# A change to a kernel

A Trainium2 kernel in raw Bass. Each change is traced through the code before it is run; then its result is given, and at the end why.

## The inputs

From the reference program:

~~~python
D_MODEL = 1024
BATCH = 1
SEQ = 512
DEPTH = 2
CHUNK = 64
Q_BLOCK = 128
N_MIXERS = 2
N_CONV_LAYERS = (DEPTH + 1) // 2
N_ATTN_LAYERS = DEPTH // 2
CONV_WIDTH = 31
N_HEADS = 8
HEAD_DIM = D_MODEL // N_HEADS // 2
V_DIM = 2 * HEAD_DIM
N_GROUPS = 4
EXPERTS_PER_GROUP = 8
N_EXPERTS = N_GROUPS * EXPERTS_PER_GROUP
TOP_K = 2
D_EXPERT = D_MODEL // 2
ROW_BLOCK = 256
EPS = 1e-6
kernel_name = "hybrid_conv_diffattn_hmoe"
_drawn_inputs = setup_inputs
def setup_inputs(seed: int = 0) -> dict:
    key = jax.random.key(seed)
    ks = iter(jax.random.split(key, 32))
    f32 = jnp.float32
    def nrm(shape, scale):
        return jax.random.normal(next(ks), shape, f32) * scale
    def gain(shape):
        return 1.0 + nrm(shape, 0.02)
    D, NC, NA = D_MODEL, N_CONV_LAYERS, N_ATTN_LAYERS
    return {
        "x": nrm((BATCH, SEQ, D), 1.0),
        "norm1_g": gain((DEPTH, D)),
        "norm2_g": gain((DEPTH, D)),
        "conv_w_in": nrm((NC, D, 2 * D), D ** -0.5),
        "conv_b_in": nrm((NC, 2 * D), 0.02),
        "conv_dw": nrm((NC, CONV_WIDTH, D), CONV_WIDTH ** -0.5),
        "conv_dw_b": nrm((NC, D), 0.02),
        "conv_ln_g": gain((NC, D)),
        "conv_ln_b": nrm((NC, D), 0.02),
        "conv_w_out": nrm((NC, D, D), D ** -0.5),
        "conv_b_out": nrm((NC, D), 0.02),
        "attn_w_qkv": nrm((NA, D, 3 * D), D ** -0.5),
        "attn_q_g": gain((NA, HEAD_DIM)),
        "attn_k_g": gain((NA, HEAD_DIM)),
        "attn_lq1": nrm((NA, HEAD_DIM), 0.1),
        "attn_lk1": nrm((NA, HEAD_DIM), 0.1),
        "attn_lq2": nrm((NA, HEAD_DIM), 0.1),
        "attn_lk2": nrm((NA, HEAD_DIM), 0.1),
        "attn_subln_g": gain((NA, V_DIM)),
        "attn_w_o": nrm((NA, D, D), D ** -0.5),
        "moe_w_grp": nrm((DEPTH, D, N_GROUPS), D ** -0.5),
        "moe_b_grp": nrm((DEPTH, N_GROUPS), 0.01),
        "moe_w_exp": nrm((DEPTH, D, N_EXPERTS), D ** -0.5),
        "moe_b_exp": nrm((DEPTH, N_EXPERTS), 0.01),
        "moe_w1": nrm((DEPTH, N_EXPERTS, D, D_EXPERT), D ** -0.5),
        "moe_w3": nrm((DEPTH, N_EXPERTS, D, D_EXPERT), D ** -0.5),
        "moe_w2": nrm((DEPTH, N_EXPERTS, D_EXPERT, D), D_EXPERT ** -0.5),
    }
def setup_inputs(seed=0):
    import zlib
    import numpy as np
    out = dict(_drawn_inputs(seed))
    spreads = {}
    factors = {'attn_q_g': 4.045,
     'attn_k_g': 3.078,
     'attn_lq1': 5.234,
     'attn_subln_g': 2.832,
     'moe_b_grp': 8.0,
     'moe_b_exp': 3.95}
    for name, (base, spread) in spreads.items():
        noise = np.random.default_rng([zlib.crc32(name.encode()), seed]).standard_normal(out[name].shape)
        drawn = base * np.exp(spread * noise) if base else spread * noise
        out[name] = __import__('jax').numpy.asarray(drawn.astype(out[name].dtype))
    for name, factor in factors.items():
        out[name] = (out[name] * factor).astype(out[name].dtype)
    return out
~~~

## The kernel

This version passes the check below. Parts that the changes do not touch are left out, as marked.

~~~python
import math
from contextlib import ExitStack
import concourse.bass as bass
from concourse import mybir
F32 = mybir.dt.float32
F16 = mybir.dt.float16
BF16 = mybir.dt.bfloat16
I32 = mybir.dt.int32
ALU = mybir.AluOpType
ACT = mybir.ActivationFunctionType
AX = mybir.AxisListType
P = 128
D = 1024
T = 512
NT = T // P
NC = D // P
# ... lines 17 to 25 left out
EXPERTS = GROUPS * PER_GROUP
D_EXPERT = 512
ROUTES = GROUPS + EXPERTS
SLOTS = 64
ASSIGN = 2 * T
OVER = (ASSIGN - 1) // (SLOTS + 1)
TILES = EXPERTS + OVER
STEPS = T // SLOTS - 1
RING = 6
UNIT = 4096
BIG = 3.0e38
# ... lines 37 to 43 stand in the diff
def trunk(nc, x, norm1_g, norm2_g, conv_w_in, conv_b_in, conv_dw, conv_dw_b, conv_ln_g, conv_ln_b,
          conv_w_out, conv_b_out, attn_w_qkv, attn_q_g, attn_k_g, attn_lq1, attn_lk1, attn_lq2,
          attn_lk2, attn_subln_g, attn_w_o, moe_w_grp, moe_b_grp, moe_w_exp, moe_b_exp, moe_w1,
          moe_w3, moe_w2, out):
    ctx = ExitStack()
    def sb(name, shape, dt=F32):
        return ctx.enter_context(nc.sbuf_tensor(name, shape, dt))
    def sem(name):
        return ctx.enter_context(nc.semaphore(name))
    with ctx:
        x_res = sb("x_res", [P, NT, D])
        hT = sb("hT", [P, NC, T])
        ring = sb("ring", [P, RING, UNIT])
        area1 = sb("area1", [P, UNIT])
        area2 = sb("area2", [P, UNIT])
        area3 = sb("area3", [P, UNIT])
        scratch = sb("scratch", [P, 5632])
# ... lines 61 to 64 left out
        iota_tile = sb("iota_tile", [P, TILES])
# ... lines 66 to 73 left out
        ones16 = sb("ones16", [P, P], F16)
        before16 = sb("before16", [P, P], F16)
        norm_g = sb("norm_g", [P, 2 * LAYERS, NC])
        w_route = sb("w_route", [P, LAYERS, NC, ROUTES])
        b_route = sb("b_route", [1, LAYERS, ROUTES])
        chan = sb("chan", [P, NC, TAPS + 5])
# ... lines 80 to 84 left out
        gain_sb = sb("gain_sb", [P, LAYERS, NC])
        ctl = sb("ctl", [1, 1 + OVER], I32)
        rows_in = sb("rows_in", [P, TILES], I32)
        rows_out = sb("rows_out", [P, TILES], I32)
        at_in = sb("at_in", [P, 2], I32)
        at_out = sb("at_out", [P, 2], I32)
        banks2 = [ctx.enter_context(nc.psum_tensor(f"banks{2 * i}_{2 * i + 1}", [P, 2, 512], F32)) for i in range(4)]
        bank = [banks2[i // 2][:, i % 2, :] for i in range(8)]
        xn_dram = [nc.dram_tensor(f"xn_dram{l}", [2 * T, D // 2], F32, kind="Internal").ap() for l in range(LAYERS)]
        y_dram = [nc.dram_tensor(f"y_dram{l}", [2 * ASSIGN, D // 2], F32, kind="Internal").ap() for l in range(LAYERS)]
        def small_at(a, n=1):
            return small[:, a:a + n]
        ssq, std, rstd = small_at(0, NT), small_at(4, NT), small_at(8, NT)
# ... lines 98 to 103 stand in the diff
        ssq_done, std_done, xn_done = sem("ssq_done"), sem("std_done"), sem("xn_done")
        xt_ready, xt_taken = sem("xt_ready"), sem("xt_taken")
        x_done = sem("x_done")
        chan_ready, chan_taken = sem("chan_ready"), sem("chan_taken")
        glu_ready, gate_done, u_done = sem("glu_ready"), sem("gate_done"), sem("u_done")
        tap_made, tap_added, conv_done, sq_done = sem("tap_made"), sem("tap_added"), sem("conv_done"), sem("sq_done")
        stats_ready, ln_var, ln_std, ln_x, ln_done = sem("stats_ready"), sem("ln_var"), sem("ln_std"), sem("ln_x"), sem("ln_done")
        mix_ready = sem("mix_ready")
        xn_stored, logits_ready, exp_in, exp_done = sem("xn_stored"), sem("logits_ready"), sem("exp_in"), sem("exp_done")
        picks_done, ranks_ready, hot_done, lists_ready, lists_done = (
            sem("picks_done"), sem("ranks_ready"), sem("hot_done"), sem("lists_ready"), sem("lists_done"))
        qk_ready, qk_sq, qk_ss, qk_root, qk_rec, qk_rs_ready, qk_scaled, qk_done = (
            sem("qk_ready"), sem("qk_sq"), sem("qk_ss"), sem("qk_root"), sem("qk_rec"), sem("qk_rs_ready"),
            sem("qk_scaled"), sem("qk_done"))
        v_ready, v_done = sem("v_ready"), sem("v_done")
        s_ready, m_done, p_done, a_done = sem("s_ready"), sem("m_done"), sem("p_done"), sem("a_done")
        aT_ready, aT_done, o_ready, o_done, o_sq = sem("aT_ready"), sem("aT_done"), sem("o_ready"), sem("o_done"), sem("o_sq")
        on_std, on_done, oT_ready, oT_done = sem("on_std"), sem("on_done"), sem("oT_ready"), sem("oT_done")
        lam_sum, lam_exp = sem("lam_sum"), sem("lam_exp")
        names = ("xT_ready", "xT_taken", "up_ready", "silu_done", "h_done", "hid_ready", "hid_taken", "y_ready", "y_taken")
        main = [{n: sem(f"{n}_main{l}") for n in names} for l in range(LAYERS)]
        over = [{n: sem(f"{n}_over{l}") for n in names} for l in range(LAYERS)]
        xe_loaded = [[sem(f"xe_loaded{l}_{s}") for s in range(2)] for l in range(LAYERS)]
        y_stored = [[sem(f"y_stored{l}_{s}") for s in range(2)] for l in range(LAYERS)]
        over_xe = [sem(f"over_xe{l}") for l in range(LAYERS)]
        over_y = [sem(f"over_y{l}") for l in range(LAYERS)]
        over_w = [sem(f"over_w{l}") for l in range(LAYERS)]
        over_w2 = [sem(f"over_w2{l}") for l in range(LAYERS)]
        at_copied = [sem(f"at_copied{l}") for l in range(LAYERS)]
        at_copied_over = [sem(f"at_copied_over{l}") for l in range(LAYERS)]
        moe_over = sem("moe_over")
        waits_alone = sem("waits_alone")
        y_loaded = [sem(f"y_loaded{t}") for t in range(NT)]
        out_stored = sem("out_stored")
        def alone(eng):
            eng.sem_inc(waits_alone, 1)
        block = ctx.enter_context(nc.Block())
        def unit(n):
            return ring[:, n % RING, :]
        def loaded(eng, n):
            eng.wait_ge(unit_loaded[n % RING], 32 * (n // RING + 1))
        def cols_dram(w, c0, width=512):
            v = w[:, c0:c0 + width].rearrange("(h p j) n -> h p j n", h=2, j=4)
            return [v[h] for h in range(2)]
# ... lines 148 to 150 left out
        def w_chunks(n):
            return unit(n).rearrange("p (c n) -> p c n", c=NC)
        xn = area1[:].rearrange("p (t f) -> p t f", t=NT)
        sq_ct = area1[:].rearrange("p (c t) -> p c t", c=NC)
        uT = area2[:].rearrange("p (c t) -> p c t", c=NC)
        chan_rows = area3[0:TAPS + 5, 0:D]
        b_out = area3[0:1, 3072:3072 + D]
        PAD = TAPS - 1
        u_buf = [scratch[:, b * (T + PAD):(b + 1) * (T + PAD)] for b in range(2)]
        base = 2 * (T + PAD)
        sg = [scratch[:, base + b * T:base + (b + 1) * T] for b in range(2)]
        tap = [scratch[:, base + (2 + b) * T:base + (3 + b) * T] for b in range(TAP_BUFS)]
        pacc = [scratch[:, base + (5 + b) * T:base + (6 + b) * T] for b in range(2)]
        acc2 = scratch[:, base + 7 * T:base + 8 * T]
        ln_mu = area3[:, 1024:1024 + T]
        ln_r = area3[:, 1024 + T:1024 + 2 * T]
        ln_t = area3[:, 1024 + 2 * T:1024 + 3 * T]
        xe = [scratch[:, s * 512:(s + 1) * 512] for s in range(2)]
        xeT = [scratch[:, 1024 + s * 512:1536 + s * 512].rearrange("p (j h k) -> p j h k", j=4, h=2) for s in range(2)]
        s_sb = [scratch[:, 2048 + s * 512:2560 + s * 512] for s in range(2)]
# ... lines 171 to 176 stand in the diff
        tmp = r2(384, NT * EXPERTS).rearrange("p (t e) -> p t e", t=NT)
        pick = [r2(512 + 128 * k, 128).rearrange("p (t e) -> p t e", t=NT) for k in range(2)]
        both = r2(768, 64).bitcast(F16).rearrange("p (t e) -> p t e", t=NT)
        rank = r2(896, 128).rearrange("p (t e) -> p t e", t=NT)
        count = r2(1024, EXPERTS)
# ... lines 182 to 189 left out
        v4 = lambda k: r2(1440 + NT * k, NT)
        v8 = lambda k: r2(1504 + 2 * NT * k, 2 * NT)
        over_cmp = r2(1600, OVER * EXPERTS)
        over_e = r2(2080, OVER + 1)
        list_f = r2(2100, TILES)
# ... lines 195 to 202 stand in the diff
        vh = [r.rearrange("p (b f) -> p b f", b=NT) for r in ring3[4:6]]
        oh = [r.rearrange("p (b f) -> p b f", b=NT) for r in ring3[6:8]]
        oT = area2[:].rearrange("p (h t) -> p h t", h=HEADS)
        qk_sqb = [area1[:, c * T:(c + 1) * T] for c in range(2)]
        qk_rs_wide = [area1[:, (4 + c) * T:(5 + c) * T] for c in range(2)]
        qk_g_sb = [area1[:, (2 + c) * T:(3 + c) * T] for c in range(2)]
        p_sb = [scratch[:, b * 1024:(b + 1) * 1024].rearrange("p (c k) -> p c k", c=2) for b in range(3)]
        a_sb = [scratch[:, 3072 + b * 512:3584 + b * 512] for b in range(2)]
        aT = [scratch[:, 4096 + b * 512:4608 + b * 512] for b in range(2)]
        junk = scratch[:, 4608:5632]
# ... lines 213 to 218 left out
        mx = scratch[:, 5120:5120 + 64].rearrange("p (i c) -> p i c", c=2)
        ps = scratch[:, 5184:5184 + 64].rearrange("p (i c) -> p i c", c=2)
        r1c = scratch[:, 5248:5248 + 32]
        o_ssq = scratch[:, 5280:5280 + 32]
        o_std = scratch[:, 5312:5312 + 32]
        o_r = scratch[:, 5344:5344 + 32]
        o_rn = scratch[:, 5376:5376 + 32]
        o_junk = scratch[:, 5408:5408 + P]
        qk_std = scratch[:, 5536:5536 + 4 * NT]
        qk_rs = scratch[:, 5552:5552 + 4 * NT]
# ... lines 229 to 236 left out
        def _(sp):
            def load_unit(dst, halves, done):
                for h in range(2):
                    sp.dma_start(dst[h], halves[h]).then_inc(done, 16)
            def chunk_halves(u):
                return [u[:, h * UNIT // 2:(h + 1) * UNIT // 2].rearrange("p (c n) -> p c n", c=4) for h in range(2)]
            def flat_halves(u):
                return [u[:, h * UNIT // 2:(h + 1) * UNIT // 2] for h in range(2)]
            def mix_unit(n, src):
                load_unit(chunk_halves(unit(n)), src, unit_loaded[n % RING])
            def moe_weights(l, freed, meanwhile):
                n0 = FIRST[l] + MIX_UNITS[l]
                w1v = moe_w1[l].rearrange("e (h p j) n -> e h p (j n)", h=2, j=4)
                w3v = moe_w3[l].rearrange("e (h p j) n -> e h p (j n)", h=2, j=4)
# ... lines 251 to 267 stand in the diff
                    e = sp.value_load(ctl[0:1, bass.ds(j + 1, 1)], min_val=0, max_val=EXPERTS - 1)
                    for k, w in enumerate(expert_units(e)):
                        load_unit(flat_halves(unit(n0 + MOE_UNITS + k)), w, over_w[l] if k < 2 else over_w2[l])
                with sp.If(n_over > 0):
                    sp.wait_ge(main[l]["y_ready"], EXPERTS - 1)
                    over_tile(0)
                meanwhile()
                with sp.If(n_over > 1):
                    with sp.Fori(1, n_over) as j:
                        sp.wait_ge(over[l]["y_ready"], j)
                        alone(sp)
                        over_tile(j)
            w_in, w_out = conv_w_in[0], conv_w_out[0]
            for t in range(NT):
                sp.dma_start(x_res[:, t, :], x[0, t * P:(t + 1) * P, :]).then_inc(x_loaded[t], 16)
                if t == 0:
                    sp.dma_start(norm_g[:, 0, :], norm1_g[0].rearrange("(h p j) -> p h j", h=2, j=4)).then_inc(gain_loaded, 16)
            mix_unit(0, cols_dram(w_in, 0))
            mix_unit(1, cols_dram(w_in, D))
            sp.dma_start(chan_rows[0:TAPS, :], conv_dw[0]).then_inc(params_loaded, 16)
            for r, vec in enumerate((conv_dw_b, conv_ln_g, conv_ln_b)):
                sp.dma_start(chan_rows[TAPS + r:TAPS + r + 1, :], vec).then_inc(params_loaded, 16)
            sp.dma_start(chan_rows[TAPS + 3:TAPS + 5, :], conv_b_in[0].rearrange("(r n) -> r n", r=2)).then_inc(params_loaded, 16)
            sp.dma_start(b_out, conv_b_out).then_inc(params_loaded, 16)
            mix_unit(2, cols_dram(w_in, 512))
            mix_unit(3, cols_dram(w_in, D + 512))
            for n in range(2):
                mix_unit(4 + n, rows_dram(w_out, n * 512))
            for n, g in ((1, norm2_g[0]), (2, norm1_g[1]), (3, norm2_g[1])):
                sp.dma_start(norm_g[:, n, :], g.rearrange("(h p j) -> p h j", h=2, j=4)).then_inc(route_loaded, 16)
            for s, (lo, vec) in enumerate(((0, attn_q_g), (64, attn_q_g), (0, attn_k_g), (64, attn_k_g))):
                sp.dma_start(qk_g[lo:lo + 64, s // 2:s // 2 + 1], vec[0].rearrange("(p o) -> p o", o=1)).then_inc(route_loaded, 16)
            sp.dma_start(sub_g[:], attn_subln_g[0].rearrange("(p o) -> p o", o=1)).then_inc(route_loaded, 16)
            for s, vec in enumerate((attn_lq1, attn_lk1, attn_lq2, attn_lk2)):
                sp.dma_start(lam_in[:, s, :], vec.to_broadcast([P, HEAD_DIM])).then_inc(route_loaded, 16)
            for l in range(LAYERS):
                for h in range(2):
                    rows = lambda w: w[l].rearrange("(h p j) n -> p h j n", h=2, j=4)[:, h]
                    sp.dma_start(w_route[:, l, 4 * h:4 * h + 4, 0:GROUPS], rows(moe_w_grp)).then_inc(route_loaded, 16)
                    sp.dma_start(w_route[:, l, 4 * h:4 * h + 4, GROUPS:ROUTES], rows(moe_w_exp)).then_inc(route_loaded, 16)
                sp.dma_start(b_route[:, l, 0:GROUPS], moe_b_grp[l:l + 1, :]).then_inc(route_loaded, 16)
                sp.dma_start(b_route[:, l, GROUPS:ROUTES], moe_b_exp[l:l + 1, :]).then_inc(route_loaded, 16)
            n0 = FIRST[1]
# ... lines 311 to 326 stand in the diff
            moe_weights(1, [(v_ready, 4), (qk_ready, 15), (qk_ready, 16), (v_ready, 8)] + [(mix_ready, 16)] * 2,
                        lambda: None)
            for t in range(NT):
                sp.wait_ge(x_done, 12 + t + 1)
                sp.dma_start(out[0, t * P:(t + 1) * P, :], x_res[:, t, :]).then_inc(out_stored, 16)
            sp.wait_ge(out_stored, 16 * NT)
        @block.gpsimd
        def _(pool):
# ... lines 335 to 354 left out
            link(g.iota(iota_tile[:], [[1, TILES]], base=0, channel_multiplier=0, allow_small_or_imprecise_dtypes=True))
# ... lines 356 to 366 left out
            for ct in range(NC):
# ... lines 368 to 373 left out
            def moe_rows(l):
                m, o = main[l], over[l]
                def gather(s, e, wait_at):
                    g.tensor_copy(at_in[:, s:s + 1], rows_in[:, bass.ds(e, 1)]).then_inc(at_copied[l], 1)
                    pool.wait_ge(at_copied[l], wait_at)
                    alone(pool)
                    g.indirect_dma_start(out=xe[s], out_offset=None, in_=xn_dram[l][:, :],
                                         in_offset=bass.IndirectOffsetOnAxis(ap=at_in[:, s:s + 1], axis=0),
                                         bounds_check=2 * T - 1, oob_is_err=False).then_inc(xe_loaded[l][s], 16)
                def scatter(s, e, wait_at):
                    g.tensor_copy(at_out[:, s:s + 1], rows_out[:, bass.ds(e, 1)]).then_inc(at_copied[l], 1)
                    pool.wait_ge(at_copied[l], wait_at)
                    pool.wait_ge(m["y_taken"], e + 1)
                    alone(pool)
                    g.indirect_dma_start(out=y_dram[l][:, :],
                                         out_offset=bass.IndirectOffsetOnAxis(ap=at_out[:, s:s + 1], axis=0),
                                         in_=y_sb[s], in_offset=None,
                                         bounds_check=2 * ASSIGN - 1, oob_is_err=False).then_inc(y_stored[l][s], 16)
                pool.wait_ge(lists_done, l + 1)
                pool.wait_ge(xn_stored, 16 * NT * (l + 1))
                for s in range(2):
                    link(g.memset(xe[s], 0.0))
# ... lines 396 to 425 stand in the diff
        @block.scalar
        def _(act):
            a = nc.scalar
            linked = [0]
            def link(ins):
# ... lines 431 to 447 left out
            def gate(ct):
                act.wait_ge(glu_ready, ct + 1)
# ... lines 450 to 452 left out
            for ct in range(NC):
# ... lines 454 to 456 left out
                for w in range(POOL_TAPS):
# ... lines 458 to 461 left out
                    a.activation(dst, u_buf[ct % 2][:, w:w + T], ACT.Copy, scale=chan[:, ct, w:w + 1]).then_inc(tap_made, 1)
                    if w == POOL_TAPS // 2 and ct + 1 < NC:
# ... lines 464 to 466 left out
            squares(NC - 1)
            act.wait_ge(ln_var, 1)
            a.activation(ln_r, ln_t, ACT.Sqrt, bias=eps[:]).then_inc(ln_std, 1)
            for ct in range(NC):
# ... lines 471 to 473 left out
            def route(l):
                n = N_MOE[l]
                for t in range(NT):
                    norm_stats(n, t)
                    act.wait_ge(xn_done, 4 * n + t + 1)
                    act.dma_start(xn_dram[l][2 * t * P:2 * (t + 1) * P, :].rearrange("(p h) f -> p h f", h=2),
                                  xn[:, t, :].rearrange("p (h f) -> p h f", h=2)).then_inc(xn_stored, 16)
# ... lines 481 to 484 left out
            def silu_of(sems, s, e1):
                act.wait_ge(sems["up_ready"], e1)
                a.activation(s_sb[s][SLOTS:P, :], bank[2 + s][0:SLOTS, :], ACT.Silu).then_inc(sems["silu_done"], 1)
            def take_y(sems, s, e1):
                act.wait_ge(sems["y_ready"], e1)
# ... lines 490 to 506 stand in the diff
                for s in range(2):
                    act.wait_ge(y_stored[l][s], 16 * (EXPERTS // 2))
                act.wait_ge(moe_over, l + 1)
                for t in range(NT):
                    act.dma_start(y_in[t], y_dram[l][4 * t * P:4 * (t + 1) * P, :].rearrange("(p r) f -> p (r f)", r=4)
# ... lines 512 to 584 left out
        def _(dve):
# ... lines 586 to 653 left out
            def add_mix(l):
                for t in range(NT):
                    for n in range(2):
                        k = 8 * l + 2 * t + n
                        dve.wait_ge(mix_ready, k + 1)
# ... lines 659 to 668 left out
            def route(l):
                bt = lambda ap, k: ap.unsqueeze(2).to_broadcast([P, ap.shape[1], k])
                dve.wait_ge(logits_ready, l + 1)
# ... lines 672 to 712 left out
                link(v.tensor_tensor(cmp_e, bt(count, STEPS), steps[:].unsqueeze(1).to_broadcast([P, EXPERTS, STEPS]), ALU.is_gt))
# ... lines 714 to 717 left out
                link(v.tensor_tensor(oc, tiles_inc[0:1, :].unsqueeze(1).to_broadcast([1, OVER, EXPERTS]),
                                     iota_tile[0:1, 0:OVER].unsqueeze(2).to_broadcast([1, OVER, EXPERTS]), ALU.is_le))
                link(v.tensor_reduce(over_e[0:1, 1:OVER + 1], oc, AX.X, ALU.add))
                link(v.tensor_copy(over_e[0:1, 0:1], tiles_inc[0:1, EXPERTS - 1:EXPERTS]))
                link(v.tensor_scalar(ctl[:], over_e[0:1, :], float(EXPERTS), None, ALU.min))
# ... lines 723 to 736 left out
                link(v.tensor_tensor(hot_slot, iota_slot[:].unsqueeze(1).to_broadcast([P, 2 * NT, P]), bt(v8(4), P), ALU.is_equal))
                link(v.tensor_tensor(hot_tile, iota_tile[:].unsqueeze(1).to_broadcast([P, 2 * NT, TILES]), bt(v8(5), TILES), ALU.is_equal))
                v.tensor_tensor(hot_tile, hot_tile, bt(assign1[:].rearrange("p k t -> p (k t)"), TILES), ALU.mult).then_inc(hot_done, 1)
                dve.wait_ge(lists_ready, l + 1)
                link(v.tensor_scalar(list_pad, bank[4][:, 256:256 + TILES], 0.0, FAR, ALU.is_equal, ALU.mult))
                link(v.tensor_scalar(list_f, bank[4][:, 256:256 + TILES], 2.0, half_m2[:], ALU.mult, ALU.add))
                link(v.tensor_tensor(rows_out[:], list_f, list_pad, ALU.add))
                link(v.tensor_scalar(list_i, rows_out[:], 1, 0x7FFFFFFE, ALU.logical_shift_right, ALU.bitwise_and))
                link(v.tensor_scalar(list_j, rows_out[:], 1, None, ALU.bitwise_and))
                v.tensor_tensor(rows_in[:], list_i, list_j, ALU.bitwise_or).then_inc(lists_done, 1)
            def take_xT(l, sems, s, e1):
                n = N_MOE[l]
                dve.wait_ge(sems["xT_ready"], e1)
                v.tensor_tensor(xeT[s].rearrange("p j h k -> p (j h) k"),
                                bank[s][:].rearrange("p (c k) -> p c k", k=SLOTS),
                                gain_jh[n], ALU.mult).then_inc(sems["xT_taken"], 1)
# ... lines 753 to 758 stand in the diff
            for l in range(LAYERS):
                n = N_MOE[l]
                g8 = gain_sb[:, l, :]
# ... lines 762 to 781 stand in the diff
                        if t >= 3:
                            take_hT(N_PRE[l + 1], t - 3)
                    dve.wait_ge(y_loaded[t], 16 * (l + 1))
                    for k in range(2):
                        ins = v.scalar_tensor_tensor(x_res[:, t, :], y_in[t][:, k * D:(k + 1) * D], gates[:, k, t:t + 1],
# ... lines 787 to 875 left out
        def _(pe):
# ... lines 877 to 905 left out
            for ct in range(NC):
# ... lines 907 to 914 left out
                last.then_inc(glu_ready, 1)
# ... lines 916 to 919 left out
            stats(NC - 1).then_inc(stats_ready, 1)
            def mix_out(l, n0, src, bias):
                for n in range(2):
                    loaded(pe, n0 + n)
                for t in range(NT):
                    for n in range(2):
# ... lines 926 to 929 left out
                        for c in range(NC):
                            if t == 0 and n == 0:
                                pe.wait_ge((ln_done, oT_done)[l], c + 1)
                            last = mm(dst[:], src[:, c, t * P:(t + 1) * P], w_chunks(n0 + n)[:, c, :],
                                      start=c == 0, stop=c == NC - 1 and not bias)
                        if bias:
                            last = mm(dst[:], ones[0:1, :], b_out[:, n * 512:(n + 1) * 512], start=False, stop=True)
                        last.then_inc(mix_ready, 1)
# ... lines 938 to 943 left out
            def logits(l, t):
# ... lines 945 to 948 left out
                for c in range(NC):
                    mm(dst, hT[:, c, t * P:(t + 1) * P], w_route[:, l, c, :], start=c == 0, stop=False)
                last = mm(dst, ones[0:1, :], b_route[:, l, :], start=False, stop=True)
                if t == NT - 1:
                    last.then_inc(logits_ready, 1)
            def route(l):
# ... lines 955 to 962 left out
                pe.wait_ge(hot_done, l + 1)
                for a in range(2 * NT):
                    last = mm(bank[4][:, 256:256 + TILES], hot_slot[:, a, :], hot_tile[:, a, :], start=a == 0, stop=a == 2 * NT - 1)
                last.then_inc(lists_ready, 1)
            def rows_T(sems, s):
# ... lines 968 to 976 stand in the diff
                        for q, w in ((0, w1c), (1, w3c)):
                            last = mm(bank[2 + s][q * SLOTS:(q + 1) * SLOTS, :], xeT[s][:, j, h, :], w[:, c, :],
                                      start=c == 0, stop=c == NC - 1)
                return last
            def hid_T(sems, s, e1):
                pe.wait_ge(sems["h_done"], e1)
                alone(pe)
                for j in range(4):
# ... lines 985 to 993 stand in the diff
                                  start=j == 0, stop=j == 3)
                return last
# ... lines 996 to 1022 stand in the diff
                    with pe.Fori(0, n_over) as j:
                        o = over[l]
# ... lines 1025 to 1034 stand in the diff
            experts(0)
            for t in range(NT):
                transpose_xn(N_PRE[1], t)
            n0 = FIRST[1]
            pe.wait_ge(xt_taken, 8 * (N_PRE[1] + 1))
            def qk_half(h, c, half):
                u = n0 + 3 * (h // 4) + c
# ... lines 1042 to 1045 left out
                for k in range(4 * half, 4 * half + 4):
                    last = mm(qk_bank[c][:], w_chunks(u)[:, k, (h % 4) * P:(h % 4 + 1) * P], hT[:, k, :], start=k == 0, stop=k == NC - 1)
# ... lines 1048 to 1065 left out
            def v_half(h, half):
                u = n0 + 3 * (h // 4) + 2
# ... lines 1068 to 1071 left out
                for t in (2 * half, 2 * half + 1):
                    for k in range(NC):
# ... lines 1074 to 1178 left out
~~~

## The check

Each version is built for the chip and then run in the instruction-level simulator with its race detector on. The run must end, and the outputs must be finite and agree with the reference within bounds. A version can fail by a data race, a semaphore race, a deadlock, NaN or inf, wrong values, a read of memory that it has not written, or a refusal by the build. The simulator fills memory that was never written with NaN and refuses most reads of bytes that still belong to an earlier tile.

## Change 1, to the kernel above

~~~diff
--- before.py
+++ after.py
@@ -37,7 +37,8 @@
 FAR = 1.0e6
 LAYERS = 2
 MIX_UNITS = (6, 8)
-MOE_UNITS = 3 * EXPERTS
+EXTRA = 2
+MOE_UNITS = 3 * (EXPERTS - 1)
 FIRST = (0, MIX_UNITS[0] + MOE_UNITS)
 ROUTE_LOADS = 16 * (12 + 6 * LAYERS)
 LAMBDA_INIT = 0.8 - 0.6 * math.exp(-0.3 * 1)
@@ -98,6 +99,7 @@
         consts_ready, params_loaded, x_loaded = sem("consts_ready"), sem("params_loaded"), [sem(f"x_loaded{t}") for t in range(NT)]
         gain_loaded, route_loaded = sem("gain_loaded"), sem("route_loaded")
         unit_loaded = [sem(f"unit_loaded{i}") for i in range(RING)]
+        extra_loaded = [sem(f"extra_loaded{k}") for k in range(3)]
         dve_chain, dve_taps = sem("dve_chain"), sem("dve_taps")
         act_chain = sem("act_chain")
         pool_chain = sem("pool_chain")
@@ -171,6 +173,7 @@
         h_sb = [scratch[0:SLOTS, 3072 + s * 512:3584 + s * 512] for s in range(2)]
         hidT = [scratch[:, 4096 + s * 256:4352 + s * 256].rearrange("p (j k) -> p j k", j=4) for s in range(2)]
         y_sb = [scratch[:, 4608 + s * 512:5120 + s * 512] for s in range(2)]
+        extra_units = (area3[:], hT[:].rearrange("p c t -> p (c t)"), area1[:])
         r2 = lambda a, n: area2[:, a:a + n]
         lg = r2(0, NT * ROUTES).rearrange("p (t r) -> p t r", t=NT)
         sel = r2(256, NT * EXPERTS).rearrange("p (t e) -> p t e", t=NT)
@@ -195,8 +198,8 @@
         list_pad = r2(2150, TILES)
         list_i = r2(2200, TILES).bitcast(I32)
         list_j = r2(2250, TILES).bitcast(I32)
-        hot_slot = area3[:, 0:NT * P].bitcast(F16).rearrange("p (k s) -> p k s", k=2 * NT)
-        hot_tile = area3[:, 1024:1024 + NT * TILES].bitcast(F16).rearrange("p (k s) -> p k s", k=2 * NT)
+        hot_slot = scratch[:, 2048:2048 + NT * P].bitcast(F16).rearrange("p (k s) -> p k s", k=2 * NT)
+        hot_tile = scratch[:, 3072:3072 + NT * TILES].bitcast(F16).rearrange("p (k s) -> p k s", k=2 * NT)
         y_in = [(area1, area2)[t // 2][:, (t % 2) * 2048:(t % 2 + 1) * 2048] for t in range(NT)]
         ring3 = [area3[:, b * T:(b + 1) * T] for b in range(8)]
         qT, kT = ring3[0:2], ring3[2:4]
@@ -251,17 +254,25 @@
                 w2v = moe_w2[l].rearrange("e (p h j) n -> e h p (j n)", h=2, j=2)
                 def expert_units(e):
                     return [[w[e, h] for h in range(2)] for w in (w1v, w3v, w2v)]
-                def load_expert_unit(i, s):
-                    src = expert_units(i * 2 + s // 3)[s % 3]
-                    load_unit(flat_halves(unit(n0 + s)), src, unit_loaded[(n0 + s) % RING])
-                for s in range(6):
-                    sp.wait_ge(*freed[s])
-                    load_expert_unit(0, s)
-                with sp.Fori(1, EXPERTS // 2) as i:
-                    for s in range(6):
-                        used = main[l]["up_ready" if s % 3 < 2 else "y_ready"]
-                        sp.wait_ge(used, i * 2 + (s // 3 - 1))
-                        load_expert_unit(i, s)
+                def load_expert(e, ring_place, freed):
+                    for k, src in enumerate(expert_units(e)):
+                        n = n0 + 3 * ring_place + k
+                        sp.wait_ge(*freed[k])
+                        load_unit(flat_halves(unit(n)), src, unit_loaded[n % RING])
+                def used(count):
+                    return [(main[l]["up_ready"], count)] * 2 + [(main[l]["y_ready"], count)]
+                load_expert(0, 0, freed[0:3])
+                load_expert(1, 1, freed[3:6])
+                extra_free = ((mix_ready, 8 * (l + 1)), (logits_ready, l + 1), (xn_stored, 16 * NT * (l + 1)))
+                for k, src in enumerate(expert_units(EXTRA)):
+                    sp.wait_ge(*extra_free[k])
+                    load_unit(flat_halves(extra_units[k]), src, extra_loaded[k])
+                load_expert(3, 2, used(1))
+                load_expert(4, 3, used(2))
+                with sp.Fori(2, EXPERTS // 2 - 1) as i:
+                    for s in range(2):
+                        load_expert(i * 2 + (s + 1), s, used(i * 2 + s))
+                load_expert(EXPERTS - 1, EXPERTS - 2, used(EXPERTS - 2))
                 sp.wait_ge(lists_done, l + 1)
                 n_over = sp.value_load(ctl[0:1, 0:1], min_val=0, max_val=OVER)
                 def over_tile(j):
@@ -311,16 +322,16 @@
             w_qkv, w_o = attn_w_qkv[0], attn_w_o[0]
             qkv_cols = (0, D, 2 * D, 512, D + 512, 2 * D + 512)
             done = main[0]
-            def last_qkv():
-                for n in range(3, 6):
+            def qkv_unit(n):
+                if n >= 3:
                     sp.wait_ge(done["up_ready" if n < 5 else "y_ready"], EXPERTS)
-                    mix_unit(n0 + n, cols_dram(w_qkv, qkv_cols[n]))
-            moe_weights(0, [(glu_ready, 4)] * 2 + [(glu_ready, 8)] * 2 + [(mix_ready, 8)] * 2, last_qkv)
+                mix_unit(n0 + n, cols_dram(w_qkv, qkv_cols[n]))
+            moe_weights(0, [(glu_ready, 4)] * 2 + [(glu_ready, 8)] * 2 + [(mix_ready, 8)] * 2, lambda: qkv_unit(3))
             sp.wait_ge(moe_over, 1)
             for t in range(NT):
                 sp.wait_ge(y_loaded[t], 16)
-            for n in range(3):
-                mix_unit(n0 + n, cols_dram(w_qkv, qkv_cols[n]))
+            for n in (0, 1, 2, 4, 5):
+                qkv_unit(n)
             sp.wait_ge(qk_ready, 8)
             for n in range(2):
                 mix_unit(n0 + 6 + n, rows_dram(w_o, n * 512))
@@ -396,30 +407,39 @@
                     gather(s, s, s + 1)
                 with pool.Fori(0, EXPERTS // 2 - 1) as i:
                     for s in range(2):
-                        scatter(s, i * 2 + s, i * 4 + (2 * s + 3))
                         pool.wait_ge(m["xT_ready"], i * 2 + (s + 1))
-                        gather(s, i * 2 + (s + 2), i * 4 + (2 * s + 4))
+                        gather(s, i * 2 + (s + 2), i * 4 + (2 * s + 3))
+                        scatter(s, i * 2 + s, i * 4 + (2 * s + 4))
+                def over_gather(j):
+                    g.tensor_copy(at_in[:, 0:1], rows_in[:, bass.ds(j + EXPERTS, 1)]).then_inc(at_copied_over[l], 1)
+                    pool.wait_ge(at_copied_over[l], j * 2 + 1)
+                    alone(pool)
+                    g.indirect_dma_start(out=xe[0], out_offset=None, in_=xn_dram[l][:, :],
+                                         in_offset=bass.IndirectOffsetOnAxis(ap=at_in[:, 0:1], axis=0),
+                                         bounds_check=2 * T - 1, oob_is_err=False).then_inc(over_xe[l], 16)
+                def over_scatter(j):
+                    g.tensor_copy(at_out[:, 0:1], rows_out[:, bass.ds(j + EXPERTS, 1)]).then_inc(at_copied_over[l], 1)
+                    pool.wait_ge(at_copied_over[l], j * 2 + 2)
+                    pool.wait_ge(o["y_taken"], j + 1)
+                    alone(pool)
+                    g.indirect_dma_start(out=y_dram[l][:, :],
+                                         out_offset=bass.IndirectOffsetOnAxis(ap=at_out[:, 0:1], axis=0),
+                                         in_=y_sb[0], in_offset=None,
+                                         bounds_check=2 * ASSIGN - 1, oob_is_err=False).then_inc(over_y[l], 16)
+                    pool.wait_ge(over_y[l], j * 16 + 16)
+                n_over = pool.value_load(ctl[0:1, 0:1], min_val=0, max_val=OVER)
+                with pool.If(n_over > 0):
+                    pool.wait_ge(m["xT_ready"], EXPERTS - 1)
+                    over_gather(0)
                 for s in range(2):
                     scatter(s, EXPERTS - 2 + s, 2 * EXPERTS - 2 + s + 1)
-                n_over = pool.value_load(ctl[0:1, 0:1], min_val=0, max_val=OVER)
                 with pool.If(n_over > 0):
-                    with pool.Fori(0, n_over) as j:
-                        pool.wait_ge(m["xT_ready"], EXPERTS)
-                        pool.wait_ge(y_stored[l][0], 16 * (EXPERTS // 2))
-                        g.tensor_copy(at_in[:, 0:1], rows_in[:, bass.ds(j + EXPERTS, 1)]).then_inc(at_copied_over[l], 1)
-                        g.tensor_copy(at_out[:, 0:1], rows_out[:, bass.ds(j + EXPERTS, 1)]).then_inc(at_copied_over[l], 1)
-                        pool.wait_ge(at_copied_over[l], j * 2 + 2)
-                        alone(pool)
-                        g.indirect_dma_start(out=xe[0], out_offset=None, in_=xn_dram[l][:, :],
-                                             in_offset=bass.IndirectOffsetOnAxis(ap=at_in[:, 0:1], axis=0),
-                                             bounds_check=2 * T - 1, oob_is_err=False).then_inc(over_xe[l], 16)
-                        pool.wait_ge(o["y_taken"], j + 1)
-                        alone(pool)
-                        g.indirect_dma_start(out=y_dram[l][:, :],
-                                             out_offset=bass.IndirectOffsetOnAxis(ap=at_out[:, 0:1], axis=0),
-                                             in_=y_sb[0], in_offset=None,
-                                             bounds_check=2 * ASSIGN - 1, oob_is_err=False).then_inc(over_y[l], 16)
-                        pool.wait_ge(over_y[l], j * 16 + 16)
+                    pool.wait_ge(y_stored[l][0], 16 * (EXPERTS // 2))
+                    over_scatter(0)
+                with pool.If(n_over > 1):
+                    with pool.Fori(1, n_over) as j:
+                        over_gather(j)
+                        over_scatter(j)
                 g.memset(step_count[:, 0:1], 0.0).then_inc(moe_over, 1)
             moe_rows(0)
             moe_rows(1)
@@ -490,17 +510,23 @@
                 a.activation(y_sb[s], bank[6 + s][:], ACT.Copy).then_inc(sems["y_taken"], 1)
             def experts(l):
                 m = main[l]
-                def pair(i, first):
-                    for s in range(2):
-                        silu_of(m, s, i * 2 + (s + 1))
-                        if not first:
-                            act.wait_ge(y_stored[l][s], i * 16)
-                        take_y(m, s, i * 2 + (s + 1))
-                pair(0, True)
-                with act.Fori(1, EXPERTS // 2) as i:
-                    pair(i, False)
+                def step(e, s, first=False):
+                    silu_of(m, s, e + 1)
+                    if not first:
+                        act.wait_ge(y_stored[l][1 - s], e * 8 - (8 + 8 * s))
+                    take_y(m, 1 - s, e)
+                silu_of(m, 0, 1)
+                step(1, 1, first=True)
+                step(2, 0, first=True)
+                with act.Fori(0, EXPERTS // 2 - 2) as i:
+                    for q in range(2):
+                        step(i * 2 + (3 + q), 1 - q)
+                step(EXPERTS - 1, 1)
+                act.wait_ge(y_stored[l][1], 8 * EXPERTS - 16)
+                take_y(m, 1, EXPERTS)
                 n_over = act.value_load(ctl[0:1, 0:1], min_val=0, max_val=OVER)
                 with act.If(n_over > 0):
+                    act.wait_ge(y_stored[l][0], 16 * (EXPERTS // 2))
                     with act.Fori(0, n_over) as j:
                         silu_of(over[l], 0, j + 1)
                         take_y(over[l], 0, j + 1)
@@ -753,6 +779,7 @@
             def hidden(sems, s, e1):
                 dve.wait_ge(sems["silu_done"], e1)
                 v.tensor_tensor(h_sb[s], s_sb[s][SLOTS:P, :], bank[2 + s][SLOTS:P, :], ALU.mult).then_inc(sems["h_done"], 1)
+            def take_hid(sems, s, e1):
                 dve.wait_ge(sems["hid_ready"], e1)
                 v.tensor_copy(hidT[s].rearrange("p j k -> p (j k)"), bank[4 + s][:, 0:256]).then_inc(sems["hid_taken"], 1)
             gain_jh = {}
@@ -762,20 +789,25 @@
                 gain_jh[n] = g8.unsqueeze(2).to_broadcast([P, NC, SLOTS])
             def experts(l):
                 m = main[l]
-                def pair(i, first, last):
-                    for s in range(2):
-                        if not (last and s == 1):
-                            take_xT(l, m, 1 - s, i * 2 + (s + 2))
-                        hidden(m, s, i * 2 + (s + 1))
+                def step(e, s):
+                    take_hid(m, 1 - s, e)
+                    take_xT(l, m, 1 - s, e + 2)
+                    hidden(m, s, e + 1)
                 take_xT(l, m, 0, 1)
+                take_xT(l, m, 1, 2)
+                hidden(m, 0, 1)
                 with dve.Fori(0, EXPERTS // 2 - 1) as i:
-                    pair(i, False, False)
-                pair(EXPERTS // 2 - 1, False, True)
+                    for q in range(2):
+                        step(i * 2 + (1 + q), 1 - q)
+                take_hid(m, 0, EXPERTS - 1)
+                hidden(m, 1, EXPERTS)
+                take_hid(m, 1, EXPERTS)
                 n_over = dve.value_load(ctl[0:1, 0:1], min_val=0, max_val=OVER)
                 with dve.If(n_over > 0):
                     with dve.Fori(0, n_over) as j:
                         take_xT(l, over[l], 0, j + 1)
                         hidden(over[l], 0, j + 1)
+                        take_hid(over[l], 0, j + 1)
                 for t in range(NT):
                     if l + 1 < LAYERS and t >= 2:
                         normalise(N_PRE[l + 1], t - 2)
@@ -968,9 +1000,9 @@
                 for j in range(4):
                     last = nc.tensor.transpose(bank[s][:, j * P:(j + 1) * P], xe[s][:, j:j + 509:4], ident[:])
                 last.then_inc(sems["xT_ready"], 1)
-            def up(sems, s, w1u, w3u, e1):
+            def up(sems, s, w1, w3, e1):
                 pe.wait_ge(sems["xT_taken"], e1)
-                w1c, w3c = w_chunks(w1u), w_chunks(w3u)
+                w1c, w3c = (w.rearrange("p (c n) -> p c n", c=NC) for w in (w1, w3))
                 for h in range(2):
                     for j in range(4):
                         c = 4 * h + j
@@ -985,9 +1017,9 @@
                     last = nc.tensor.transpose(bank[4 + s][:, j * SLOTS:(j + 1) * SLOTS], h_sb[s][:, j:j + 509:4],
                                                ident[0:SLOTS, 0:SLOTS])
                 last.then_inc(sems["hid_ready"], 1)
-            def down(sems, s, w2u, e1):
+            def down(sems, s, w2, e1):
                 pe.wait_ge(sems["hid_taken"], e1)
-                w2c = unit(w2u).rearrange("p (j n) -> p j n", j=4)
+                w2c = w2.rearrange("p (j n) -> p j n", j=4)
                 for j in range(4):
                     for q in range(2):
                         last = mm(bank[6 + s][q * SLOTS:(q + 1) * SLOTS, :], hidT[s][:, j, :], w2c[:, j, q * 512:(q + 1) * 512],
@@ -996,27 +1028,43 @@
             def experts(l):
                 m = main[l]
                 n0 = FIRST[l] + MIX_UNITS[l]
-                def pair(i, first, last_pair):
-                    for s in range(2):
-                        w1u, w3u, w2u = n0 + 3 * s, n0 + 3 * s + 1, n0 + 3 * s + 2
-                        pe.wait_ge(unit_loaded[w1u % RING], i * 32 + 32 * (w1u // RING + 1))
-                        pe.wait_ge(unit_loaded[w3u % RING], i * 32 + 32 * (w3u // RING + 1))
-                        up(m, s, w1u, w3u, i * 2 + (s + 1)).then_inc(m["up_ready"], 1)
-                        if not (last_pair and s == 1):
-                            nxt = 16 * s
-                            pe.wait_ge(xe_loaded[l][1 - s], i * 16 + (16 + nxt))
-                            rows_T(m, 1 - s)
-                        hid_T(m, s, i * 2 + (s + 1))
-                        pe.wait_ge(unit_loaded[w2u % RING], i * 32 + 32 * (w2u // RING + 1))
-                        if not first:
-                            pe.wait_ge(m["y_taken"], i * 2 + (s - 1))
-                        down(m, s, w2u, i * 2 + (s + 1)).then_inc(m["y_ready"], 1)
-                pe.wait_ge(xe_loaded[l][0], 16)
-                rows_T(m, 0)
-                pair(0, True, False)
-                with pe.Fori(1, EXPERTS // 2 - 1) as i:
-                    pair(i, False, False)
-                pair(EXPERTS // 2 - 1, False, True)
+                def up_step(e, s, weights):
+                    (w1, *w1_loaded), (w3, *w3_loaded), _ = weights
+                    pe.wait_ge(*w1_loaded)
+                    pe.wait_ge(*w3_loaded)
+                    up(m, s, w1, w3, e + 1).then_inc(m["up_ready"], 1)
+                def rows_step(e, s):
+                    pe.wait_ge(xe_loaded[l][s], e * 8 + (16 - 8 * s))
+                    rows_T(m, s)
+                def down_step(e, s, weights, first=False):
+                    w2, *w2_loaded = weights[2]
+                    pe.wait_ge(*w2_loaded)
+                    if not first:
+                        pe.wait_ge(m["y_taken"], e - 1)
+                    down(m, s, w2, e + 1).then_inc(m["y_ready"], 1)
+                def step(e, s, weights, before, first=False, last=False):
+                    up_step(e, s, weights)
+                    hid_T(m, 1 - s, e)
+                    if not last:
+                        rows_step(e + 1, 1 - s)
+                    down_step(e - 1, 1 - s, before, first)
+                def in_ring(place, i=0):
+                    units = [n0 + 3 * place + k for k in range(3)]
+                    return [(unit(n), unit_loaded[n % RING], i * 32 + 32 * (n // RING + 1)) for n in units]
+                extra = [(extra_units[k], extra_loaded[k], 32 * (l + 1)) for k in range(3)]
+                rows_step(0, 0)
+                rows_step(1, 1)
+                up_step(0, 0, in_ring(0))
+                step(1, 1, in_ring(1), in_ring(0), first=True)
+                step(2, 0, extra, in_ring(1), first=True)
+                step(3, 1, in_ring(2), extra)
+                with pe.Fori(0, EXPERTS // 2 - 3) as i:
+                    for q in range(2):
+                        step(i * 2 + (4 + q), q, in_ring(3 + q, i), in_ring(2 + q, i))
+                step(EXPERTS - 2, 0, in_ring(EXPERTS - 3), in_ring(EXPERTS - 4))
+                step(EXPERTS - 1, 1, in_ring(EXPERTS - 2), in_ring(EXPERTS - 3), last=True)
+                hid_T(m, 1, EXPERTS)
+                down_step(EXPERTS - 1, 1, in_ring(EXPERTS - 2))
                 n_over = pe.value_load(ctl[0:1, 0:1], min_val=0, max_val=OVER)
                 n1 = n0 + MOE_UNITS
                 with pe.If(n_over > 0):
@@ -1025,10 +1073,10 @@
                         pe.wait_ge(over_xe[l], j * 16 + 16)
                         rows_T(o, 0)
                         pe.wait_ge(over_w[l], j * 64 + 64)
-                        up(o, 0, n1, n1 + 1, j + 1).then_inc(o["up_ready"], 1)
+                        up(o, 0, unit(n1), unit(n1 + 1), j + 1).then_inc(o["up_ready"], 1)
                         hid_T(o, 0, j + 1)
                         pe.wait_ge(over_w2[l], j * 32 + 32)
-                        down(o, 0, n1 + 2, j + 1).then_inc(o["y_ready"], 1)
+                        down(o, 0, unit(n1 + 2), j + 1).then_inc(o["y_ready"], 1)
             mix_out(0, 4, uT, True)
             route(0)
             pe.wait_ge(lists_done, 1)
~~~

### Trace

1. The diff in order, with no judgement yet.
- Constants: `MOE_UNITS` 96 to 93, `EXTRA = 2`, and `FIRST[1]` 102 to 99.
- `extra_loaded[3]` is new. `extra_units` covers area3, hT and area1.
- hot_slot and hot_tile move from area3 to scratch 2048 and 3072.
- SP: `load_expert`, the extra loads, and the order of the qkv units.
- Pool: gather before scatter, and split overflow helpers on `at_copied_over`, `over_xe`, `over_y`.
- ACT: `step` takes y one expert late, with `y_stored` waits.
- DVE: `take_hid` is split off and the loop is skewed.
- PE: `up_step`, `rows_step`, `down_step`, `in_ring`, and a skewed loop over banks 0 to 7.

2. Ring numbering. Expert 0 has place 0, expert 1 place 1, and expert e>=3 place e-1.
- In the SP loop, i=2 loads expert 5 with ring place 0 (true place 4, same slots) after `used(4)`. Place 4 replaces place 2, which held expert 3 and is free at count 4.
- At i=14 experts 29 and 30 are loaded under counts 28 and 29. Expert 31 at place 30 waits for 30, and the place it replaces held expert 29.
- PE `in_ring(3 + q, i)` at i=0, q=0 with n0=6 gives unit 15, slot 3, value 96. Units 3, 9 and 15 are three loads of 32. At i=12 the value is 480, the fifteenth load, unit 87. The counts agree.

3. Do the mixer units still match their `freed` list in layer 1? Units 99 to 106 occupy slots 3,4,5,0,1,2,3,4. MoE units 107 to 112 fall on slots 5,0,1,2,3,4. These replace v, q, k, v, w_o, w_o, which is the order of `(v_ready, 4), (qk_ready, 15), (qk_ready, 16), (v_ready, 8)` and the two `mix_ready` entries. Layer 0 overflow uses units 99 to 101 in slots 3 to 5, last held by expert 30, and SP waits for y_ready 31. `qkv_unit(3)` takes slot 0 after up_ready 32. All of it is ordered.

4. Extra buffers. Each has 4096 floats per partition.
- area3 waits for mix_ready 8(l+1), after the PE reads of b_out. In layer 1, oT_done has put the attention buffers behind that point.
- hT waits for logits_ready, behind the last logits matmul.
- area1 waits for xn_stored, and the same queue already waited for logits_ready, so the transposes of xn have finished as well.
- PE waits 32(l+1) on each `extra_loaded`, and one load of two DMAs per layer gives that count.

Each buffer's reuse follows PE work issued after these reads.

5. Hot lists. hot_slot takes scratch 2048 to 2560 and hot_tile 3072 to 3260. Could s_sb[0] or h_sb[0] overwrite them early? Silu waits for up_ready, issued by PE after the list matmuls. xe ends at 1024 and junk starts at 4608. Conv taps and attention p/a buffers precede logits_ready. Left-out lines place a few other route names, and nothing printed conflicts.

6. Pool counts. Two initial gathers leave at_copied at 2. For i=0 the waits are 3,4,5,6; for i=14 they are 59,60,61,62; the tail is 63,64. The gather for expert e+2 waits xT_ready e+1, so xe is free. Overflow waits are 1,2 and then 3,4. `over_gather(0)` waits xT_ready 31, which covers expert 30 in xe[0]. The overflow scatter first waits y_stored[0] 256, matching sixteen scatters.

7. PE and DVE skew. PE step(1): up 1, hid_T 0, rows 2, down 0. DVE step(1): take_hid 0, take_xT 2, hidden 1. No circular order arises there.
- `rows_step` values: expert 2 waits 32, expert 5 waits 48, expert 31 waits 256. All equal the gather counts of the slot.
- up(e) overwrites bank[2+s], last used by e-2. hid_T(e-2) waited h_done e-1 in step e-1.
- down(e) waits y_taken e-1, which covers e-2 in bank[6+s].
- DVE ends at e=30 in its loop, then handles hid 30, hidden 31 and hid 31.

These hold.

8. ACT skew. In `step(e, s)` the take is `take_y(m, 1 - s, e)`, that is expert e-1 into y_sb[1-s], last used by expert e-3. The needed count on y_stored[1-s] is 16 times the number of scatters through expert e-3. The line is `act.wait_ge(y_stored[l][1 - s], e * 8 - (8 + 8 * s))`.
- e=3, s=1: the need is 16 for expert 0; the line gives 24-16 = 8.
- e=4, s=0: the need is 16 for expert 1; the line gives 32-8 = 24.
- e=5, s=1: need 32, given 24.
- e=30, s=0: need 224, given 232.
- e=31, s=1: need 240, given 232.

The closing wait `8 * EXPERTS - 16` = 240 before expert 31 is exact, so only the step formula is off.

9. Is 24 at e=4 reachable by another increment? y_stored[l][1] receives only `.then_inc(y_stored[l][s], 16)` from `scatter` with s=1. Scatter of expert 1 brings it to 16. The next is scatter of expert 3, which waits `pool.wait_ge(m["y_taken"], e + 1)`, that is 4. y_taken reaches 4 only with `take_y(m, 1, 4)`, which stands in the ACT queue directly behind the wait for 24. So ACT waits on Pool and Pool on ACT. Layer 0 restarts nothing and has no earlier count on this semaphore. PE then stops at down of expert 5, which wants y_taken 4.

10. What about the too-low wait at e=3? The Trainium skill's DMA page says that intermediate counts of a DMA do not tell which bytes have landed, so a threshold of 8 could pass during scatter of expert 0 on hardware and let ACT overwrite y_sb[0] early. If the simulator adds 16 in one step, or ACT already knows the scatter to be complete, the wait passes cleanly. This hazard depends on how increments are modelled; the cycle in step 9 does not.

11. Weighing. Ring counts, extra buffers, Pool counts and PE/DVE skew all close. The ACT formula gives 24 where only 16 can arrive, on every schedule and for any data, in layer 0 at expert 3. The early threshold of 8 is a possible race met slightly sooner, but not certain. The forecast is a hang, with the race as the less likely alternative.

Verdict before the run: it deadlocks (chance of passing: 2 in 100).

### Result

The version deadlocked.

~~~text
DeadlockException: Deadlock detected!
simulate(): machine quiescent with 14 timeline(s) still parked — deadlock:
  Core 0: ACT waits for PL, PL waits for ACT.
  The program has branches, so an instruction said to be still to come may never run.
  Core 0: ACT is stuck at I-1533 (EventSemaphore, just before kernel.py:510): y_stored0_1 (Sem217) is 16 and must be >= 24. PL I-924 (DMACopy, kernel.py:399) adds 16 on each pass of its loop, and PL is stuck in that loop at I-921; 1 more instruction would add to it.
  Core 0: PL is stuck at I-921 (EventSemaphore, just before kernel.py:399): y_taken_main0 (Sem184) is 3 and must be >= 4. ACT I-1523 (Activation, kernel.py:510) adds 1 on each pass of its loop, and ACT is stuck in that loop at I-1533; 3 more instructions would add to it.
  Core 0: SP is stuck at I-191 (DMACopy, kernel.py:243): y_ready_main0 (Sem183) is 4 and must be >= 5. PE I-4318 (Matmult, kernel.py:1025) adds 1 on each pass of its loop, and PE is stuck 
~~~

## Trying a fix

Steps 8 and 9 found it: ACT's `y_stored0_1` 16 against 24, and PL's `y_taken_main0` 3 against 4. The repair must supply `e * 8 - (16 - 8 * s)`, the scatters through expert e-3. SP's `y_ready_main0` 4 against 5 follows; the cut message hides the rest.

~~~diff
--- before.py
+++ after.py
@@ -514,5 +514,5 @@
                     silu_of(m, s, e + 1)
                     if not first:
-                        act.wait_ge(y_stored[l][1 - s], e * 8 - (8 + 8 * s))
+                        act.wait_ge(y_stored[l][1 - s], e * 8 - (16 - 8 * s))
                     take_y(m, 1 - s, e)
                 silu_of(m, 0, 1)
~~~

The waits become 16 at e=3 and e=4, 32 at e=5, 224 at e=30 and 240 at e=31, each exactly the scatters through expert e-3. That breaks the cycle and also closes the early pass at 8. The next scatter of the slot follows the take, so no uncounted increment races. No space or increment changes. The remaining risk is a second fault beyond expert 3, in the overflow or layer 1, that the deadlock hid. Chance of passing: 85 in 100.

The patched version failed with a data race.

~~~text
RaceCondition: Single-core race (core 0)
WRITE(at_out) without proper synchronization with prior op READ(at_out) that updates y_stored0_1 to 240, but this WRITE only waited on y_stored0_1 >= 224.
Prior Instruction I-924 :  PL DMACopy out=[dt.float32@y_dram0_set:[[512, 2048], [1, 512]]] in=[dt.float32@scratch_set+5120:[[5632, 128], [1, 512]], dt.int32@at_out_set+1:[[2, 128], [1, 1]], R[Pool_val_2047_922]] queue=qPoolDynamic mode=Copy oob_is_err=False cce_op=AluOpType.bypass single_packet=False ant_dge_precooked=False  update:S[y_stored0_1]+=16
Current Instruction I-954 :  PL TensorCopy out=[dt.int32@at_out_set+1:[[2, 128], [1, 1]]] in=[dt.int32@rows_out_set+31:[[47, 128], [1, 1]]]  update:S[at_copied0]++1
~~~

### A second try, on top of the first

The first try cured the deadlock; a race that it hid now shows. The Pool's copy for expert 31 (I-954, `rows_out` column 31) overwrites `at_out` column 1 while the scatter of expert 29, which brings `y_stored0_1` to 240, may still read it; only 224 was waited for, ACT's value at e=30. The old loop issued `gather` 31 behind that scatter, and PE's `rows_T` passed that order on through `y_taken` 31. Change 1 puts each gather before its scatter. Earlier copies still have gather e+1 between scatters e-2 and e-1; expert 31 has none. The repair must supply 240 before that copy. The tail loop is a place for it; a wait inside `scatter` would stand in every step.

~~~diff
--- before.py
+++ after.py
@@ -433,4 +433,5 @@
                     over_gather(0)
                 for s in range(2):
+                    pool.wait_ge(y_stored[l][s], 16 * (EXPERTS // 2 - 1))
                     scatter(s, EXPERTS - 2 + s, 2 * EXPERTS - 2 + s + 1)
                 with pool.If(n_over > 0):
~~~

Fifteen scatters per slot, through experts 28 and 29, give 240. All are issued before the tail, so both waits can end; the sixteenth follows its wait in the queue and cannot race with the count. The overflow copies already wait for 256 or for `over_y`, and each `at_in` copy follows `xT_ready`. No count or space changes. A fault in the overflow or in layer 1, which this run did not reach, remains the risk. Chance of passing: 82 in 100.

The patched version passed the check.

The run confirms both patches together. The first was run alone and gave the race above; the second was not run without the first, and the patched version was not run on a chip. Slot 1's wait cures the race; slot 0's asks more than needed. It gives up overlap of the last copies with earlier scatters. "each `at_in` copy follows `xT_ready`" is false: the first two gathers wait on none, and from j = 1 `over_gather(j)` rests on `over_scatter(j - 1)`, which waits for the overflow's `y_taken` and for `over_y`. `over_gather(0)` precedes the raced copy, so the overflow may have been reached.

## Why change 1 failed

The first rule comes from the code: a wait must not need an increment that depends on an instruction queued behind it. The old `pair` asked `i * 16` of the slot whose result it was about to take, so its threshold grew by one scatter per pair and had no parity term. The skewed `step` takes the other slot's result, so it must subtract `16 - 8 * s`, that is `8 + 8 * (1 - s)`; the line subtracts `8 + 8 * s`, the term of the wrong slot.

A chip would hang as well, because the code's own waits form the cycle and nothing in it depends on timing (not run).

The second rule: an offset column that an indirect DMA reads may be rewritten only after a wait or an explicit drain that is ordered after that read. `at_copied` counts the copies and says nothing of the DMA's reads. The old order supplied this only indirectly, through a later gather that PE waited for; moving the gathers forward left the last copy uncovered.

The trace in hindsight. The forecast was right. Step 9 decided it on the need of 16 tabulated in step 8, and both counts match the message.
Step 9 has a false side remark: "PE then stops at down of expert 5, which wants y_taken 4". In `step(5, ...)` PE reaches `rows_step(6, 0)` first, which wants 6*8+16 = 64 on `xe_loaded[l][0]`. Pool issues the gather of expert 6 only after the scatter of expert 3. So `down` of expert 4 is never reached, in line with y_ready_main0 standing at 4.
Step 10's early overwrite, which step 11 keeps as a possible race, does not follow from the threshold of 8 at e=3. `take_y(m, 0, 3)` also waits for `y_ready` 3, which PE raises after `rows_step(3, 1)` has waited for the gather of expert 3. That gather is queued behind the scatter of expert 0, and on each ring its writes follow that scatter's reads. The message's y_taken_main0 of 3 shows that this take ran, and no race was reported. Step 5 rested partly on left-out lines.
Step 6 counted the Pool waits rightly but never asked when `at_out` may be rewritten.

To carry over. When a software pipeline is skewed so that one engine takes results one item late over alternating buffers, recompute each closed-form wait threshold for both parities at the first trips, and check that no required increment depends on an instruction queued behind the wait. When DMAs are reordered as well, check at every trip, the last ones included, what orders each rewrite of bytes that a DMA reads, such as an offset column, after that read.
